# A change to a kernel

A Trainium2 kernel in Tile for eight cores. Each change is traced through the code before it is run; then its result is given, and at the end why.

## The inputs

From the reference program:

~~~python
D_MODEL = 1024
BATCH = 1
SEQ = 512
DEPTH = 2
N_MIXERS = 2
N_RWKV_LAYERS = (DEPTH + 1) // 2
N_ATTN_LAYERS = DEPTH // 2
RWKV_HEAD_SIZE = 64
RWKV_HEADS = D_MODEL // RWKV_HEAD_SIZE
RWKV_DECAY_LORA = max(32, int(round(1.8 * D_MODEL ** 0.5 / 32)) * 32)
RWKV_AAA_LORA = max(32, int(round(1.8 * D_MODEL ** 0.5 / 32)) * 32)
RWKV_MV_LORA = max(32, int(round(1.3 * D_MODEL ** 0.5 / 32)) * 32)
RWKV_GATE_LORA = max(32, int(round(0.6 * D_MODEL ** 0.8 / 32)) * 32)
RWKV_LN_EPS = 64e-5
ATTN_HEAD_DIM = 64
ATTN_HEADS = D_MODEL // ATTN_HEAD_DIM
DILATION_PAIRS = ((128, 1), (512, 4), (2048, 16))
N_GROUPS = len(DILATION_PAIRS)
BAND_BLOCK = max(w // d for w, d in DILATION_PAIRS)
NUM_BUCKETS = 32
MAX_DISTANCE = max(w for w, _ in DILATION_PAIRS)
NEG_INF = -1e30
D_FF = -(-8 * D_MODEL // (3 * 256)) * 256
RMS_EPS = 1e-6
kernel_name = "hybrid_rwkv7_dilated_attn_trunk"
~~~

The reference program's inputs, by name, type and shape, before any split over the cores:

~~~text
x: bfloat16 [1, 512, 1024]
mix_norm: bfloat16 [2, 1024]
ffn_norm: bfloat16 [2, 1024]
ffn_w_in: bfloat16 [2, 1024, 5632]
ffn_w_out: bfloat16 [2, 2816, 1024]
rwkv_mu: bfloat16 [1, 6, 1024]
rwkv_w_rkv: bfloat16 [1, 3, 1024, 1024]
rwkv_w0: bfloat16 [1, 1024]
rwkv_w1: bfloat16 [1, 1024, 64]
rwkv_w2: bfloat16 [1, 64, 1024]
rwkv_a0: bfloat16 [1, 1024]
rwkv_a1: bfloat16 [1, 1024, 64]
rwkv_a2: bfloat16 [1, 64, 1024]
rwkv_v0: bfloat16 [0, 1024]
rwkv_v1: bfloat16 [0, 1024, 32]
rwkv_v2: bfloat16 [0, 32, 1024]
rwkv_g1: bfloat16 [1, 1024, 160]
rwkv_g2: bfloat16 [1, 160, 1024]
rwkv_k_k: bfloat16 [1, 1024]
rwkv_k_a: bfloat16 [1, 1024]
rwkv_r_k: bfloat16 [1, 1024]
rwkv_ln_w: bfloat16 [1, 1024]
rwkv_ln_b: bfloat16 [1, 1024]
rwkv_w_o: bfloat16 [1, 1024, 1024]
attn_w_qkv: bfloat16 [1, 1024, 9216]
attn_q_gain: bfloat16 [1, 3, 64]
attn_k_gain: bfloat16 [1, 3, 64]
attn_w_o: bfloat16 [1, 1024, 1024]
rel_bias: bfloat16 [32, 48]
~~~

## The kernel

This version passes the check below. Parts that the changes do not touch are left out, as marked.

~~~python
import math
import ml_dtypes
import numpy as np
import concourse.bass as bass
from concourse import mybir
from concourse.kernels.custom_comms import mesh
A8 = ("core_a", "core_b", "hbm")
RG = [list(range(8))]
BF = mybir.dt.bfloat16
F32 = mybir.dt.float32
HF = mybir.dt.float16
AF = mybir.ActivationFunctionType
OP = mybir.AluOpType
AX = mybir.AxisListType
NEG = -1e30
T = 512
AGP, AGR, A2A = "R p f -> S p R f", "R p f -> S (R p) f", "R p S f -> S p R f"
# ... lines 18 to 40 left out
def _constants():
# ... lines 42 to 50 left out
    iu = (q <= c) * 1.0
# ... lines 52 to 55 left out
    cm = np.concatenate([ident, rev, ones, center, o64, r1024, su, iu, sl, i64], 1)
# ... lines 57 to 71 left out
def kernel(tc, ins, outs):
    nc = tc.nc
    V, S, G, PE = nc.vector, nc.scalar, nc.gpsimd, nc.tensor
# ... lines 75 to 78 left out
    cm_d = nc.inline_tensor(cm_np, name="cmat")
    oh_d = nc.inline_tensor(oh_np, name="onehot")
    fm_d = nc.inline_tensor(fm_np, name="fmat")
    id_d = nc.inline_tensor(np.eye(128).astype(np.float16), name="idmat")
    with (
        tc.sbuf_pool(name="sb", bufs=1) as sb,
        tc.psum_pool(name="pp", bufs=8) as pp,
        tc.tile_pool(name="dr", bufs=1, space=bass.MemoryType.DRAM) as dr,
        tc.manual_schedule(engines={mybir.EngineType.Activation, mybir.EngineType.PE, mybir.EngineType.DVE, mybir.EngineType.Pool}),
    ):
        cur = [sb]
        def tl(name, shape, dt=BF, tag=None, bufs=None, pool=None):
            return (pool or cur[0]).tile(shape, dt, name=name, tag=tag or name, bufs=bufs)
        phase = tc.sbuf_pool(name="pa", bufs=1)
        pa = phase.__enter__()
        def ps(name, shape=(128, 512), dt=F32):
            return pp.tile(list(shape), dt, name=name, tag="ps")
        def ld(t, src, eng=None):
            (eng or nc.sync).dma_start(out=t, in_=src)
        def dump(name, ap):
            if DUMP == name:
                n, w = ap.shape[0], ap.shape[1]
                d = tl("dump", [n, w])
                V.tensor_copy(out=d[:], in_=ap)
                nc.sync.dma_start(out=out[0, 0:n, 0:w], in_=d[:])
        def dump2(name, a, b):
            if DUMP == name:
                d = tl("dump", [128, 512])
                V.tensor_copy(out=d[:, 0:256], in_=a)
                V.tensor_copy(out=d[:, 256:512], in_=b)
                nc.sync.dma_start(out=out[0, 0:128, 0:512], in_=d[:])
        HS = [slice(0, 256), slice(256, 512)]
        def table(name):
            S.preload_act_table_set(name)
        LNEXP, TANH, SILU = "natural_log_exp_and_others", "exp_and_others", "silu_and_others"
        table(LNEXP)
# ... lines 115 to 121 stand in the diff
            if i == 2:
                mu = tl("mu", [128, 6, 8], pool=pa)
                ld(mu[:], ins["rwkv_mu"][0].rearrange("a (p k) -> p a k", k=8))
                g0 = tl("g0", [128, 8])
                ld(g0[:], ins["mix_norm"][0].rearrange("(p k) -> p k", k=8))
# ... lines 127 to 132 stand in the diff
        w1, a1, g1 = [tl(n, [128, 8, w], pool=pa) for n, w in (("w1", 64), ("a1", 64), ("g1", 160))]
        wr = tl("wr", [128, 3, 8, 128], pool=pa)
        def load_wr(i):
            ld(wr[:, i], ins["rwkv_w_rkv"][0, i].rearrange("(p k) n -> p k n", k=8))
        load_wr(1)
        for t, n in ((w1, "rwkv_w1"), (a1, "rwkv_a1"), (g1, "rwkv_g1")):
            ld(t[:], ins[n][0].rearrange("(p k) n -> p k n", k=8))
        load_wr(0)
        load_wr(2)
        def load_in(l):
            w = tl(f"wi{l}", [128, 2, 8, 352], pool=sb if l == 0 else None)
            for j in range(2):
                ld(w[:, j], ins["ffn_w_in"][l, :, bass.ds(pid * 352 + 2816 * j, 352)].rearrange("(k p) n -> p k n", p=128))
            return w
        def load_out(l):
            wo = tl(f"wfo{l}", [128, 3, 1024], pool=sb if l == 0 else None)
            for m in range(3):
                n = min(128, 352 - 128 * m)
                ld(wo[0:n, m], ins["ffn_w_out"][l, 128 * m:128 * m + n, :])
            return wo
        names = ("rwkv_w0", "rwkv_a0", "rwkv_k_k", "rwkv_k_a", "rwkv_r_k", "rwkv_ln_w", "rwkv_ln_b")
        vb = tl("vb", [128, 7])
        vf = tl("vecf", [128, 7], F32)
        vec = {n[5:]: vf[:, i:i + 1] for i, n in enumerate(names)}
        for i, n in enumerate(names):
            ld(vb[:, i:i + 1], ins[n][0].rearrange("(p o) -> p o", o=1))
        w2 = tl("w2", [64, 128], pool=pa)
        ld(w2[:], ins["rwkv_w2"][0])
        a2 = tl("a2", [64, 128], pool=pa)
        ld(a2[:], ins["rwkv_a2"][0])
        ld(cm[:], cm_d[:, :])
        gainf = tl("gainf", [128, 3, 8], F32)
        todo = []
        def chore(n):
            for _ in range(n):
                if todo:
                    w, gi, k = todo.pop(0)
                    V.tensor_scalar(out=w[:, :, k], in0=w[:, :, k], scalar1=gainf[:, gi, k:k + 1], scalar2=None, op0=OP.mult)
        def fold(w, gi, eng, ks=range(8)):
            for k in ks:
                eng.tensor_scalar(out=w[:, :, k], in0=w[:, :, k], scalar1=gainf[:, gi, k:k + 1], scalar2=None, op0=OP.mult)
        def const(name, val, dt=F32, shape=(128, 1)):
            t = tl(name, list(shape), dt)
            G.memset(t[:], val)
            return t
        eps6 = const("eps6", 1e-6)
        epsln = const("epsln", 64e-5)
        epskk = const("epskk", 9 * math.log(2.0))
        eps12 = const("eps12", 1e-12)
        one1 = const("one1", 1.0, BF)
        epsr = const("epsr", 1e-6 / 1024, BF, (8, 128))
        rm2 = const("rm2", 1.0, BF, (128, 512))
        G.memset(rm2[:].rearrange("p (c t) -> p c t", t=64)[:, :, 0:1], 0.0)
        cur[0] = pa
        def warm(n):
            scratch = ps("scratch")
            for _ in range(n):
                PE.matmul(scratch[:], rmask[:, 0:128], rmask[:], start=True, stop=True)
        def fill(n):
            scratch = ps("scratch", (128, 256))
            for _ in range(n):
                PE.matmul(scratch[:], rmask[:, 0:128], rmask[:, 0:256], start=True, stop=True)
        gm = tl("gm", [128, 6, 8], F32)
        G.tensor_tensor(out=gm[:], in0=mu[:], in1=g0[:].unsqueeze(1).to_broadcast([128, 6, 8]), op=OP.mult)
        gn = tl("gn", [128, 6, 8], F32)
        G.tensor_tensor(out=gn[:], in0=g0[:].unsqueeze(1).to_broadcast([128, 6, 8]), in1=gm[:], op=OP.subtract)
        g0b = tl("g0b", [128, 8, 64], HF)
        G.tensor_copy(out=g0b[:], in_=g0[:].unsqueeze(2).to_broadcast([128, 8, 64]))
        mub = [tl(f"mub{i}", [128, 8, 64], HF) for i in range(3)]
# ... lines 202 to 220 stand in the diff
            V.tensor_scalar(out=dgs[i][:], in0=idh[:], scalar1=rs0[:, i:i + 1], scalar2=None, op0=OP.mult)
        def flip(i):
            for j in range(2):
                p = trps[i, j] = ps("trp", (128, 4, 128))
                for k in range(4):
                    PE.matmul(p[:, k], xt[i][:, 4 * j + k::8], dgs[i][:], start=True, stop=True)
        def land(i, j):
            o = hT[:, 4 * j:4 * j + 4, 1 + 128 * i:129 + 128 * i]
            if j == 0:
                S.activation(out=o, in_=trps[i, j][:], func=AF.Copy)
# ... lines 231 to 254 stand in the diff
            eng.tensor_scalar(out=t[:, i, k], in0=wr[:, i, k], scalar1=gg[:, i, k:k + 1], scalar2=None, op0=OP.mult)
        def scale_w(i, eng, which=(0, 1)):
            for j in which:
                t, gg = wrs[1 - j], (gn, gm)[j]
                for k in range(8):
                    if eng is S:
                        S.activation(out=t[:, i, k], in_=wr[:, i, k], func=AF.Copy, scale=gg[:, i, k:k + 1])
                    else:
                        eng.tensor_scalar(out=t[:, i, k], in0=wr[:, i, k], scalar1=gg[:, i, k:k + 1], scalar2=None, op0=OP.mult)
        scale_w(1, S, (0,))
        scale_w(1, G, (1,))
        table(TANH)
        ho = tl("ho", [128, 8, 65], HF)
        V.tensor_copy(out=ho[:], in_=hT[:, :, bass.ds(vpid * 64, 65)])
        xx = tl("xx", [128, 8, 64], HF)
        V.tensor_tensor(out=xx[:], in0=ho[:, :, 0:64], in1=ho[:, :, 1:65], op=OP.subtract)
        hog = tl("hog", [128, 8, 64], HF)
        V.tensor_tensor(out=hog[:], in0=ho[:, :, 1:65], in1=g0b[:], op=OP.mult)
        xm = []
        for i in range(3):
            t = tl(f"xm{i}", [128, 8, 64], HF)
# ... lines 276 to 285 stand in the diff
        def lora(parts):
# ... lines 287 to 297 stand in the diff
        V.tensor_scalar(out=hv[:, 1:2], in0=vec["a0"], scalar1=0.5, scalar2=None, op0=OP.mult)
        V.tensor_scalar(out=hv[:, 2:3], in0=vec["k_a"], scalar1=0.5, scalar2=None, op0=OP.mult)
        V.tensor_scalar(out=hv[:, 3:4], in0=vec["k_a"], scalar1=-0.5, scalar2=1.0, op0=OP.mult, op1=OP.add)
        for k in range(8):
            scale_k(0, V, 0, k)
        hwa_s = tl("hwa_s", [64, 2, 64], HF)
        S.activation(out=hwa_s[:, 0], in_=pl[0][0:64, 0], func=AF.Tanh)
        S.activation(out=hwa_s[:, 1], in_=pl[0][0:64, 1], func=AF.Copy)
        sg = tl("sg", [128, 2, 64], F32)
        G.memset(sg[:], 0.0)
        S.activation(out=sg[:, 0], in_=pl[1][:, 0], func=AF.Tanh, scale=0.5)
        S.activation(out=sg[0:32, 1], in_=pl[1][0:32, 1], func=AF.Tanh, scale=0.5)
        hg_s = tl("hg_s", [128, 2, 64], HF)
        V.tensor_scalar(out=hg_s[:], in0=sg[:], scalar1=0.5, scalar2=0.5, op0=OP.mult, op1=OP.add)
        hwa = tl("hwa", [64, 8, 2, 64], HF)
        hgx = tl("hgx", [128, 8, 2, 64], HF)
        hw, ha, hga, hgb = hwa[:, :, 0], hwa[:, :, 1], hgx[:, :, 0], hgx[0:32, :, 1]
        with tc.collective(replica_groups=RG, shared_outs=[hwa[:], hgx[:]], sems=2) as cc:
            pat = "R p a f -> S p R a f"
            incs = [cc.remote_dma_broadcast_einops(d[:], s_[:], remote_sem=cc.sems[i], repeat=pat) for i, (d, s_) in enumerate(((hwa, hwa_s), (hgx, hg_s)))]
            for i, d in enumerate((hwa, hgx)):
                cc.wait_inc(cc.sems[i], incs[i], acquire=[d[:]])
        ex = tl("ex", [128, 8, 66], BF)
        G.memset(ex[:, :, 0:2], 1.0)
        scale_w(2, G)
        token = tl("token", [1, 8], HF)
        first = nc.sync.dma_start(out=token[:], in_=hgx[0:1, 0, 0, 0:8])
        cur[0] = sb
        with tc.issue_after(first.ins if hasattr(first, "ins") else first):
            gains = tl("gains", [128, 3, 8], pool=sb)
            for i, gsrc in enumerate((ins["ffn_norm"][0], ins["mix_norm"][1], ins["ffn_norm"][1])):
                ld(gains[:, i], gsrc.rearrange("(k p) -> p k", p=128))
            wi0 = load_in(0)
            g2a = tl("g2a", [128, 128], pool=pa)
            ld(g2a[:], ins["rwkv_g2"][0, 0:128])
            g2b = tl("g2b", [32, 128], pool=pa)
            ld(g2b[:], ins["rwkv_g2"][0, 128:160])
            xs = tl("xs", [128, 4, 128], pool=pa)
            ld(xs[:], x[:, bass.ds(pid * 128, 128)].rearrange("(i p) d -> p i d", p=128))
            wo0 = tl("wo0", [128, 8, 128], pool=sb)
            ld(wo0[:], ins["rwkv_w_o"][0].rearrange("(k p) n -> p k n", p=128))
            wq = tl("wq", [128, 9, 8, 128])
            for j in range(9):
                ld(wq[:, j], ins["attn_w_qkv"][0, :, bass.ds(pid * 128 + 1024 * j, 128)].rearrange("(k p) n -> p k n", p=128))
        cur[0] = pa
        def copy_s(name, p):
# ... lines 344 to 355 stand in the diff
            PE.matmul(pw[:].rearrange("p (r t) -> p r t", t=64), w2[:], hw, start=True, stop=True)
            pa_ = ps("pa")
            PE.matmul(pa_[:].rearrange("p (r t) -> p r t", t=64), a2[:], ha, start=True, stop=True)
            tw = tl("tw", [128, 512], F32, tag="xt0")
            S.activation(out=tw[:], in_=pw[:], func=AF.Tanh, scale=0.5, bias=hv[:, 0:1])
            ta = tl("ta", [128, 512], HF)
            S.activation(out=ta[:], in_=pa_[:], func=AF.Tanh, scale=0.5, bias=hv[:, 1:2])
            hk["tw"], hk["ta"] = tw, ta
        def lengths():
# ... lines 365 to 376 stand in the diff
        V.tensor_tensor_scan(out=cum[:], data0=rm2[:], data1=ldc[:], initial=0.0, op0=OP.mult, op1=OP.add)
        rnb = tl("rnb", [128, 512], F32)
        S.activation(out=rnb[:], in_=rn[:], func=AF.Ln, scale=float(2 ** 18))
        S.activation(out=rnb[:], in_=rnb[:], func=AF.Exp, scale=-0.5, bias=epskk[:])
        def c3(t):
            return t[:].rearrange("p (c t) -> p c t", t=64)
        S.activation(out=ex[:, :, 2:66], in_=c3(cum), func=AF.Exp)
        e0, e1 = ex[:, :, 1:65], ex[:, :, 2:66]
        e2 = tl("e2", [128, 512], BF)
        S.activation(out=e2[:], in_=cum[:], func=AF.Exp, scale=-1.0)
        lamc = tl("lamc", [128, 8], F32)
        S.activation(out=lamc[:], in_=c3(cum)[:, :, 63], func=AF.Exp)
        r_ = copy_s("rf", pr_)
        pv0 = ps("prkv")
        vat = [0]
        def vstep(n):
# ... lines 393 to 399 stand in the diff
        V.tensor_tensor(out=c3(at), in0=c3(kkn), in1=e0, op=OP.mult)
        av = tl("av", [128, 512], HF)
        V.tensor_scalar(out=av[:], in0=ta[:], scalar1=-0.5, scalar2=-0.5, op0=OP.mult, op1=OP.add)
        bv = tl("bv", [128, 512], HF)
        V.tensor_tensor(out=bv[:], in0=kkn[:], in1=av[:], op=OP.mult)
        bt = tl("bt", [128, 512], BF)
        V.tensor_tensor(out=bt[:], in0=bv[:], in1=e2[:], op=OP.mult)
        rk = tl("rk", [128, 512], HF)
        kco = tl("kco", [128, 512], HF)
        k2 = tl("k2", [128, 512], HF)
        kt = tl("kt", [128, 512], BF)
        rt = tl("rt", [128, 512], BF)
        def make_kt():
            V.tensor_scalar(out=kco[:], in0=ta[:], scalar1=hv[:, 2:3], scalar2=hv[:, 3:4], op0=OP.mult, op1=OP.add)
            V.tensor_tensor(out=k2[:], in0=k_[:], in1=kco[:], op=OP.mult)
            V.tensor_tensor(out=kt[:], in0=k2[:], in1=e2[:], op=OP.mult)
            G.tensor_scalar(out=rk[:], in0=k2[:], scalar1=vec["r_k"], scalar2=None, op0=OP.mult)
            G.tensor_tensor(out=rk[:], in0=rk[:], in1=r_[:], op=OP.mult)
            fold(wi0, 0, G, range(2, 8))
        def make_rt():
            V.tensor_tensor(out=c3(rt), in0=c3(r_), in1=e1, op=OP.mult)
        G.tensor_copy(out=gainf[:], in_=gains[:])
        fold(wi0, 0, G, range(2))
        def hc(hf):
            for c in range(4 * hf, 4 * hf + 4):
                for h in range(2):
                    yield slice(64 * h, 64 * h + 64), slice(64 * c, 64 * c + 64), slice(64 * c - 256 * hf, 64 * c + 64 - 256 * hf)
        def quad(p, lhs, rhs, hf, ll=False, rl=False):
            for a, b, l in hc(hf):
                PE.matmul(p[a, l], lhs[a, l if ll else b], rhs[a, l if rl else b], start=True, stop=True)
        def v3(ap):
            return ap.rearrange("p (c t) -> p c t", t=64)
        def bc(mask, n=8):
            return mask.unsqueeze(1).to_broadcast([128, n, 64])
        def masked(name, hf, pairs, mask, dt=HF):
            p = ps("p" + name)
            for j, (lhs, rhs) in enumerate(pairs):
                quad(p[:, 256 * j:256 * j + 256], lhs, rhs, hf)
            n = 256 * len(pairs)
            t = tl(f"{name}{hf}", [128, n], BF)
            V.tensor_tensor(out=v3(t[:]), in0=v3(p[:, 0:n]), in1=bc(mask, n // 64), op=OP.mult)
            return t
        def tok(name, src, dt=BF):
# ... lines 443 to 447 left out
            S.activation(out=t[:], in_=p[:], func=AF.Copy)
# ... lines 449 to 452 left out
        vstep(3)
        toks["btt"] = tok("btt", bt)
        cp, cq, tT, akT = [0, 0], [0, 0], [0, 0], [0, 0]
        for hf in H2:
            cp[hf] = masked("pN", hf, ((at, bt),), sl)[:]
            cq[hf] = masked("qT", hf, ((bt, at),), su)[:]
        vstep(4)
        for hf in H2:
            t = tl(f"tT{hf}", [128, 256], HF)
            V.tensor_tensor(out=v3(t[:]), in0=v3(cq[hf]), in1=bc(i64, 4), op=OP.add)
            tT[hf] = t[:]
        rbk = [None, None]
        held = {}
        def power(lev, hf):
            n = 512 if lev < 4 else 256
            pp2 = ps("pp2")
            quad(pp2[:, 0:256], cq[hf], cp[hf], hf, True, True)
            if lev < 4:
                quad(pp2[:, 256:512], cp[hf], cq[hf], hf, True, True)
            t = tl(f"npq{hf}", [128, 512], HF, bufs=2)
            S.activation(out=t[:, 0:n], in_=pp2[:, 0:n], func=AF.Copy)
            cp[hf], cq[hf] = t[:, 0:256], t[:, 256:512]
        def absorb(hf):
            pt = ps("pt", (128, 256))
            quad(pt[:], cp[hf], tT[hf], hf, True, True)
            nt = tl(f"nt{hf}", [128, 256], HF, bufs=2)
            V.tensor_tensor(out=nt[:], in0=pt[:], in1=tT[hf], op=OP.add)
            tT[hf] = nt[:]
        for lev in range(5):
            for hf in H2:
                if lev > 0:
                    absorb(hf)
                power(lev, hf)
            if lev == 0:
                vstep(2)
                make_kt()
            if lev == 1:
# ... lines 490 to 495 stand in the diff
            if lev == 3:
                toks["vt"] = tok("vt", v_, HF)
                rbk[0] = masked("rbk", 0, ((bt, rt), (kt, rt)), iu)
        zs = tl("zs", [128, 512], HF)
        pz = ps("pz")
        for hf in H2:
            quad(pz[:, HS[hf]], akT[hf], toks["vt"], hf, True, False)
        S.activation(out=zs[:], in_=pz[:], func=AF.Copy)
        for hf in H2:
            absorb(hf)
        toks["ktt"] = tok("ktt", kt)
        att, vt, btt, ktt = [toks[n] for n in ("att", "vt", "btt", "ktt")]
        W, U0, MT, GT, pNn, py = [[None, None] for _ in range(6)]
        def part_w(hf):
            pW = ps("pW", (128, 256))
            quad(pW[:], tT[hf], att, hf, True, False)
            W[hf] = tl(f"W{hf}", [128, 256], BF)
            S.activation(out=W[hf][:], in_=pW[:], func=AF.Copy)
            pU = ps("pU", (128, 256))
            quad(pU[:], tT[hf], zs, hf, True, False)
            U0[hf] = tl(f"U0{hf}", [128, 256], HF)
            V.tensor_copy(out=U0[hf][:], in_=pU[:])
        def part_m(hf):
            pM = ps("pM", (128, 256))
            quad(pM[:], W[hf], btt, hf, True, False)
            MT[hf] = tl(f"MT{hf}", [128, 256], BF)
            V.tensor_tensor(out=v3(MT[hf][:]), in0=v3(pM[:]), in1=bc(i64, 4), op=OP.add)
            pNn[hf] = ps("pNn", (128, 256))
            for i, (a, b, l) in enumerate(hc(hf)):
                PE.matmul(pNn[hf][a, l], btt[a, b], U0[hf][a, l], start=(i < 2), stop=False, skip_group_check=True)
                PE.matmul(pNn[hf][a, l], ktt[a, b], vt[a, b], start=False, stop=True, skip_group_check=True)
        def part_g(hf):
            pG = ps("pG", (128, 256))
            quad(pG[:], W[hf], rbk[hf], hf, True, True)
            GT[hf] = tl(f"GT{hf}", [128, 256], HF)
            V.tensor_tensor(out=GT[hf][:], in0=pG[:], in1=rt[:, HS[hf]], op=OP.add)
            py[hf] = ps("py", (128, 256))
            for i, (a, b, l) in enumerate(hc(hf)):
                l2 = slice(l.start + 256, l.stop + 256)
                PE.matmul(py[hf][a, l], U0[hf][a, l], rbk[hf][a, l], start=(i < 2), stop=False, skip_group_check=True)
                PE.matmul(py[hf][a, l], vt[a, b], rbk[hf][a, l2], start=False, stop=True, skip_group_check=True)
        def bank(c):
            return c // 4, slice(64 * (c % 4), 64 * (c % 4) + 64)
        st = {}
        def advance(c):
            f, l = bank(c)
            if c > 0:
                for h in range(2):
                    a = slice(64 * h, 64 * h + 64)
# ... lines 545 to 548 left out
        def readout(c):
            f, l = bank(c)
            for h in range(2):
                a = slice(64 * h, 64 * h + 64)
                PE.matmul(py[f][a, l], st[c][a], GT[f][a, l], start=False, stop=True, skip_group_check=True)
        gnt = {}
        def norm_a(hf):
            yb = tl("yb", [128, 256], HF, bufs=2)
            S.activation(out=yb[:], in_=py[hf][:], func=AF.Copy)
            gnt[hf] = yb
        def norm_b(hf):
# ... lines 560 to 562 left out
            S.activation(out=ysq[:], in_=pc[:], func=AF.Square)
            gnt[hf] = (pc, ysq)
        def bonus(hf):
            t = bg[:, HS[hf]]
            V.tensor_tensor(out=t, in0=pb[:, HS[hf]], in1=v_[:, HS[hf]], op=OP.mult)
            V.scalar_tensor_tensor(out=t, in0=t, scalar=vec["ln_b"], in1=gate[:, HS[hf]], op0=OP.add, op1=OP.mult)
        def norm_c(hf):
# ... lines 570 to 573 left out
            V.tensor_tensor(out=yc[:], in0=pc[:], in1=gw[:, HS[hf]], op=OP.mult)
            rl = tl("rl", [128, 256], F32, bufs=2)
            S.activation(out=rl[:], in_=pv[:], func=AF.Ln, bias=epsln[:])
            S.activation(out=rl[:], in_=rl[:], func=AF.Exp, scale=-0.5)
            gnt[hf] = (yc, rl)
        def norm_d(hf):
# ... lines 580 to 583 left out
            V.tensor_tensor(out=yo[:], in0=yn[:], in1=bg[:, HS[hf]], op=OP.add)
# ... lines 585 to 587 left out
        def send(cc, i, *pairs):
            inc = 0
            for dst, src, pat in pairs:
                kw = {"rearrange": pat} if pat == A2A else {"repeat": pat}
                inc += cc.remote_dma_broadcast_einops(dst, src, remote_sem=cc.sems[i], **kw)
            return cc, i, inc, [d for d, _, _ in pairs]
        def recv(sent):
            cc, i, inc, outs = sent
            cc.wait_inc(cc.sems[i], inc, acquire=outs)
# ... lines 597 to 599 left out
        def mix_out(name, hf, ga, w, res):
# ... lines 601 to 604 left out
            V.tensor_tensor(out=t[:], in0=p[:], in1=res, op=OP.add)
            return t
        def square(xr):
            s2 = tl("s2", [128, 256], BF, bufs=2, pool=sb)
            S.activation(out=s2[:], in_=xr[:], func=AF.Square)
# ... lines 610 to 616 left out
        def rstd(hf, sp):
# ... lines 618 to 620 left out
            S.activation(out=rs[:], in_=pr[:], func=AF.Ln, bias=eps6[:])
            S.activation(out=rs[:], in_=rs[:], func=AF.Exp, scale=-0.5)
# ... lines 623 to 646 left out
        def evac(i, o, p):
            if i % 2 == 0:
                S.activation(out=o, in_=p, func=AF.Copy)
            else:
                V.tensor_copy(out=o, in_=p)
        def ffn_out(hf, acts, wo, hook=None):
            snd = big(f"ga{hf}")
            for e in range(4):
                p = ps("pfo", (128, 2, 256))
                for d in range(2):
                    c = 128 * (2 * e + d)
                    for m, (a, n) in enumerate(acts):
                        PE.matmul(p[:, d], wo[0:n, m, c:c + 128], a[0:n], start=(m == 0), stop=(m == 2))
                evac(e, snd[:, 2 * e:2 * e + 2], p[:])
                if e == 1 and hook:
                    hook()
            return snd
        def ffn_sum(name, hf, rcv, res):
            p = ps("pfs", (128, 256))
            for k in range(8):
                PE.matmul(p[:], ident, rcv[:, k], start=(k == 0), stop=(k == 7))
            t = tl(f"xf{name}{hf}", [128, 256], HF)
            V.tensor_tensor(out=t[:], in0=p[:], in1=res[:], op=OP.add)
            return t
        yo, ga = [0, 0], [big(f"ga{hf}") for hf in H2]
        hg, sp = [big(f"hg{hf}") for hf in H2], [tl(f"sp{hf}", [8, 256], pool=sb) for hf in H2]
        bw = block([t[:] for t in ga + hg + sp], 6)
        cc = bw.__enter__()
        gate = tl("gate", [128, 512], HF)
        gw = tl("gw", [128, 512], HF)
        bg = tl("bg", [128, 512], HF)
        part_w(0)
        pg = ps("pg")
        PE.matmul(pg[:].rearrange("p (r t) -> p r t", t=64), g2a[:], hga, start=True, stop=False)
        part_m(0)
        advance(0)
# ... lines 683 to 693 stand in the diff
        readout(3)
# ... lines 695 to 709 stand in the diff
        yo[0] = norm_d(0)
        g0_ = send(cc, 0, (ga[0][:], yo[0][:], AGP))
        norm_a(1)
        fill(2)
        norm_b(1)
        fill(2)
        norm_c(1)
        bonus(1)
        yo[1] = norm_d(1)
        px = ps("px", (128, 512))
        for i in range(4):
            PE.matmul(px[:, 128 * i:128 * i + 128], xs[:, i], ident, start=True, stop=True)
        x0 = tl("x0", [128, 512], HF, pool=sb)
        S.activation(out=x0[:], in_=px[:], func=AF.Copy)
        g1_ = send(cc, 1, (ga[1][:], yo[1][:], AGP))
        recv(g0_)
        fill(9)
        x1, rs, acts, x2, s2 = [[0, 0] for _ in range(5)]
        late = {}
        def rowsum(cc, i, hf, sp):
            late[hf] = send(cc, i, (sp[hf][:], sumrow(s2[hf])[:], AGR))
        x1[0] = mix_out("a", 0, ga[0], wo0, x0[:, HS[0]])
        h0_ = send(cc, 2, (hg[0][:], x1[0][:], AGP))
        s2[0] = square(x1[0])
        fill(6)
        rowsum(cc, 3, 0, sp)
        recv(g1_)
        x1[1] = mix_out("a", 1, ga[1], wo0, x0[:, HS[1]])
        h1_ = send(cc, 4, (hg[1][:], x1[1][:], AGP))
        s2[1] = square(x1[1])
        fill(2)
        recv(h0_)
        g00 = gu_mm(0, hg[0], wi0, lambda: rowsum(cc, 5, 1, sp))
        recv(late[0])
        recv(h1_)
        recv(late[1])
# ... lines 746 to 751 left out
        with tc.issue_after(go.ins if hasattr(go, "ins") else go):
            ffw0 = wi0, load_out(0)
            oh = tl("oh", [33, 3, 512])
            ld(oh[:], oh_d[:, :, :])
            fm = tl("fm", [128, 516], F32)
            ld(fm[:], fm_d[:, :])
            tb = tl("tb", [33, 3, 2])
            G.memset(tb[32:33], 1.0)
            ld(tb[0:32], ins["rel_bias"].rearrange("b (g x) -> b g x", g=3)[:, :, bass.ds(pid * 2, 2)])
            qkg = tl("qkg", [128, 6])
            for h in range(2):
                ld(qkg[64 * h:64 * h + 64, 0:3], ins["attn_q_gain"][0].rearrange("g e -> e g"))
                ld(qkg[64 * h:64 * h + 64, 3:6], ins["attn_k_gain"][0].rearrange("g e -> e g"))
# ... lines 765 to 781 left out
        rcv = [big(f"rcv{hf}") for hf in H2]
        hg2, sp2 = [tl(f"hq{hf}", [128, 8, 256], HF) for hf in H2], [tl(f"sq{hf}", [8, 256]) for hf in H2]
        bf = block([t[:] for t in rcv + hg2 + sp2], 6)
        cc = bf.__enter__()
        r0_ = send(cc, 0, (rcv[0][:], ffn_out(0, acts[0], ffw0[1])[:], A2A))
# ... lines 787 to 791 left out
        for g in range(3):
            S.activation(out=tvs[32 * g:32 * g + 2], in_=p[32 * g:32 * g + 2], func=AF.Copy)
            ld(tvd[:, g], tvs[32 * g:32 * g + 2])
        biasr = tl("biasr", [128, 2, 512], pool=sb)
        bias = tl("bias", [128, 2, 512], pool=sb)
        for h in range(2):
            for g, (o, n) in enumerate(((0, 256), (256, 128), (384, 128))):
                v = tvd[h:h + 1, g, :]
                ld(biasr[:, h, o:o + n], bass.AP(v.tensor, v.offset, [[1, 128], [1, n]]))
# ... lines 801 to 805 left out
        x2[0] = ffn_sum("a", 0, rcv[0], x1[0])
        s2[0] = square(x2[0])
        h0_ = send(cc, 1, (hg2[0][:], x2[0][:], AGP))
        r1_ = send(cc, 3, (rcv[1][:], ffn_out(1, acts[1], ffw0[1], lambda: rowsum(cc, 2, 0, sp2))[:], A2A))
# ... lines 810 to 812 left out
        def finish_a():
            x2[1] = ffn_sum("a", 1, rcv[1], x1[1])
            late["h"] = send(cc, 4, (hg2[1][:], x2[1][:], AGP))
            s2[1] = square(x2[1])
        wo1 = tl("wo1", [128, 8, 128])
        def finish_b():
            rowsum(cc, 5, 1, sp2)
# ... lines 820 to 824 left out
            with tc.issue_after(go.ins if hasattr(go, "ins") else go):
                late["ffw1"] = load_in(1), load_out(1)
                ld(wo1[:], ins["attn_w_o"][0].rearrange("(k p) n -> p k n", p=128))
# ... lines 828 to 834 left out
        def qk_a(hf, g):
# ... lines 836 to 840 left out
            S.activation(out=s1[:], in_=p[:], func=AF.Square)
            held[hf, g] = (p, s1)
        def qk_b(hf, g):
# ... lines 844 to 849 left out
            S.activation(out=l1[:], in_=p2[:], func=AF.Ln, bias=eps12[:])
            S.activation(out=l1[:], in_=l1[:], func=AF.Exp, scale=-0.5)
            for c in range(2):
                V.scalar_tensor_tensor(out=qk[g][c][:, HS[hf]], in0=p[:, c], scalar=qkgf[:, 3 * c + g:3 * c + g + 1], in1=l1[:, c], op0=OP.mult, op1=OP.mult)
        def rcols(hf):
# ... lines 855 to 858 left out
            S.activation(out=o, in_=prc[:], func=AF.Ln, bias=eps6[:])
            S.activation(out=o, in_=o, func=AF.Exp, scale=-0.5)
        def class_rcols():
# ... lines 862 to 866 left out
            S.activation(out=o, in_=prc[:], func=AF.Ln, bias=eps6[:])
            S.activation(out=o, in_=o, func=AF.Exp, scale=-0.5)
# ... lines 869 to 885 left out
        def flip_bias():
            for h in range(2):
                p = ps("pbi")
                PE.matmul(p[:], rev, biasr[:, h], start=True, stop=True)
                V.tensor_copy(out=bias[:, h], in_=p[:])
        def logits(s, h, e):
            a = slice(64 * h, 64 * h + 64)
# ... lines 893 to 904 left out
            for j in range(2):
                z = lo if j == 0 else 0
                o = 256 * j
                V.tensor_tensor_reduce(
                    out=x_[:, o + z:o + 256], in0=p[:, o + z:o + 256], in1=bias[:, h, 256 * s + z:256 * s + 256],
                    scale=-1.0, scalar=-NEG, op0=OP.add, op1=OP.min, accum_out=stat[:, 2 * s, 0, h, 2 * e + j:2 * e + j + 1],
                )
            return x_, lo
        def expo(s, h, e, p, lo):
            x_ = tl("pexp", [128, 512], HF, bufs=3)
            for j in range(2):
                z = 256 * j + (lo if j == 0 else 0)
                S.activation(out=x_[:, z:256 * j + 256], in_=p[:, z:256 * j + 256], func=AF.Exp, scale=-1.0, bias=stat[:, 2 * s, 0, h, 2 * e + j:2 * e + j + 1], accum_out=stat[:, 2 * s, 1, h, 2 * e + j:2 * e + j + 1])
            return x_, lo
        def turn(s, h, e, x_, lo):
            pt_ = ps("ptr", (128, 512), HF)
            for j in range(lo // 128, 4):
                PE.transpose(pt_[:, 128 * j:128 * j + 128], x_[:, 128 * j:128 * j + 128], idh[:])
# ... lines 923 to 927 left out
        def lg(*ii):
            for i in ii:
                L[i] = logits(*U[i])
        def ex(*ii):
            for i in ii:
                L[i] = expo(*U[i], *L[i])
        def tr(*ii):
            for i in ii:
                L[i] = turn(*U[i], *L[i])
        def kp(*ii):
            for i in ii:
# ... lines 939 to 951 left out
        def pv_near():
            for h in range(2):
                hh = slice(64 * h, 64 * h + 64)
# ... lines 955 to 960 left out
        def pv_far(e):
            for h in range(2):
                hh = slice(64 * h, 64 * h + 64)
# ... lines 964 to 1019 left out
        po = [ps("po", (128, 2, 256)) for _ in H2]
# ... lines 1021 to 1032 left out
        V.tensor_copy(out=stat[:, 1].rearrange("p a b c -> p (a b) c"), in_=prm[0][:])
# ... lines 1034 to 1036 left out
        V.tensor_tensor(out=M[:], in0=stat[:, 0, 0], in1=stat[:, 1, 0], op=OP.min)
        ww = tl("ww", [128, 2, 2, 4], F32)
        V.tensor_tensor(out=ww[:].rearrange("p a b c -> p a (b c)"), in0=M[:].rearrange("p b c -> p (b c)").unsqueeze(1).to_broadcast([128, 2, 8]), in1=stat[:, 0:2, 0].rearrange("p a b c -> p a (b c)"), op=OP.subtract)
        S.activation(out=ww[:], in_=ww[:], func=AF.Exp)
        pos = [tl(f"pos{hf}", [128, 2, 256], F32) for hf in H2]
        for hf in H2:
            S.activation(out=pos[hf][:], in_=po[hf][:], func=AF.Copy)
        zz = tl("zz", [128, 2, 2, 4], F32)
        V.tensor_tensor(out=zz[:], in0=ww[:], in1=stat[:, 0:2, 1], op=OP.mult)
        zt = tl("zt", [128, 2, 4], F32)
        V.tensor_tensor(out=zt[:], in0=zz[:, 0], in1=zz[:, 1], op=OP.add)
        V.reciprocal(out=zt[:], in_=zt[:])
        wv = tl("wv", [128, 2, 2, 4], HF)
        V.tensor_tensor(out=wv[:].rearrange("p a b c -> p a (b c)"), in0=ww[:].rearrange("p a b c -> p a (b c)"), in1=zt[:].rearrange("p b c -> p (b c)").unsqueeze(1).to_broadcast([128, 2, 8]), op=OP.mult)
        x3, rs3, acts = [[0, 0] for _ in range(3)]
# ... lines 1052 to 1055 left out
        cc = ba.__enter__()
        gs = []
        oT = [0, 0]
        for hf in H2:
            p = ps("pwb", (128, 2, 256))
            for j in range(2):
                for h in range(2):
                    for b in range(2):
                        PE.matmul(p[64 * h:64 * h + 64, j, 128 * b:128 * b + 128], wv[:, j, h, 2 * hf + b:2 * hf + b + 1].to_broadcast([128, 64]), idh[:], start=True, stop=True)
            oo = tl("oo", [128, 2, 256], HF, bufs=2)
            V.tensor_tensor(out=oo[:], in0=p[:], in1=pos[hf][:], op=OP.mult)
            oT[hf] = tl(f"oT{hf}", [128, 256], HF)
            V.tensor_tensor(out=oT[hf][:], in0=oo[:, 0], in1=oo[:, 1], op=OP.add)
            gs.append(send(cc, hf, (ga[hf][:], oT[hf][:], AGP)))
        dump2("oT", oT[0][:], oT[1][:])
        fill(14)
        hs = []
        for hf in H2:
            recv(gs[hf])
            x3[hf] = mix_out("b", hf, ga[hf], wo1, x2[hf][:])
            hs.append(send(cc, 2 + hf, (hg3[hf], x3[hf][:], AGP)))
            s2[hf] = square(x3[hf])
        rowsum(cc, 4, 0, sp3)
        fill(2)
        recv(hs[0])
        g00 = gu_mm(0, hg3[0], ffw1[0], lambda: rowsum(cc, 5, 1, sp3))
        recv(late[0])
        recv(hs[1])
        recv(late[1])
        ba.__exit__(None, None, None)
        dump2("x3", x3[0][:], x3[1][:])
        xsel = tl("xsel", [128, 4, 128], HF)
        ld(xsel[:].unsqueeze(1), hgt[:, bass.ds(pid // 4, 1), bass.ds((pid % 2) * 4, 4), bass.ds(((pid // 2) % 2) * 128, 128)])
        rs3[0] = rstd(0, sp3[0])
        g00 = gu_ev(0, g00, rs3[0])
        g01 = gu_mm(1, hg3[0], ffw1[0], lambda: second(rs3, sp3))
        acts[0] = [act(0, 0, g00), act(0, 1, gu_ev(1, g01, rs3[0])), gate_up(0, 2, hg3[0], rs3[0], ffw1[0])]
        acts[1] = [gate_up(1, m, hg3[1], rs3[1], ffw1[0]) for m in range(3)]
        CH = tuple((128 * j, 128) for j in range(4))
        fina, finb = [tl(f"fin{j}", [128, 8, 256], BF) for j in range(2)]
        fin = [t[:, :, o:o + 128] for t in (fina, finb) for o in (0, 128)]
        rcv = [tl(f"rc{j}", [128, 8, n], HF) for j, (_, n) in enumerate(CH)]
# ... lines 1098 to 1113 stand in the diff
            p = ps("pfs", (128, w))
            for k in range(w // 128):
                PE.matmul(p[:, 128 * k:128 * k + 128], xsel[:, c // 128 + k], ident, start=(k == 0), stop=False, skip_group_check=True)
            for k in range(8):
                PE.matmul(p[:], ident, rcv[j][:, k], start=False, stop=(k == 7), skip_group_check=True)
# ... lines 1119 to 1125 stand in the diff
        for f in fs:
            recv(f)
        be.__exit__(None, None, None)
        oo_ = out[0].rearrange("(i p) (f j n) -> j f p i n", p=128, f=2, j=2)
        for j, t in enumerate((fina, finb)):
            for b in range(2):
                ld(oo_[j, b], t[:, b::2], (nc.sync, nc.scalar)[b])
        phase.__exit__(None, None, None)
~~~

## The check

Each version is built for the chip and then run in the instruction-level simulator with its race detector on. The run must end, and the outputs must be finite and agree with the reference within bounds. A version can fail by a data race, a semaphore race, a deadlock, NaN or inf, wrong values, a read of memory that it has not written, or a refusal by the build. The simulator fills memory that was never written with NaN and refuses most reads of bytes that still belong to an earlier tile. Tile gives a tile its slot at its first write; tiles of one tag take their slots in the order in which the code first writes them, while other ready work may be reordered; a deadlock over slots is found when the kernel is built.

## Change 1, to the kernel above

~~~diff
--- before.py
+++ after.py
@@ -115,7 +115,6 @@
         rmask = tl("rmask", [128, 512])
         G.memset(rmask[:], 1.0)
         idh = tl("idh", [128, 128], HF)
-        ld(idh[:], id_d[:, :])
         x = ins["x"][0]
         xt = []
         for i in range(4):
@@ -127,6 +126,8 @@
             t = tl(f"xt{i}", [128, 1024], pool=pa)
             ld(t[:], x[128 * i:128 * i + 128, :])
             xt.append(t)
+            if i == 0:
+                ld(idh[:], id_d[:, :])
         cm = tl("cm", [128, 6 * 128 + 256])
         ident, rev, bones, center, o64, r1024 = [cm[:, 128 * i:128 * i + 128] for i in range(6)]
         su, iu, sl, i64 = [cm[:, 768 + 64 * i:832 + 64 * i] for i in range(4)]
@@ -202,19 +203,19 @@
         for i in range(3):
             G.tensor_tensor(out=mub[i][:], in0=g0b[:], in1=mu[:, 3 + i].unsqueeze(2).to_broadcast([128, 8, 64]), op=OP.mult)
         warm(7)
-        ssq = tl("ssq", [128, 4], F32)
+        ssq = tl("ssq", [128, 4, 2], F32)
+        ssqb = [tl(f"ssqb{i}", [128, 1], F32) for i in range(4)]
         rs0 = tl("rs0", [128, 4], F32)
         hT = tl("hT", [128, 8, 513], HF)
         G.memset(hT[:, :, 0:1], 0.0)
         junk = [tl(f"junk{i}", [128, 1024], BF) for i in range(2)]
         def sumsq(i):
-            if i % 2 == 0:
-                S.activation(out=junk[0][:], in_=xt[i][:], func=AF.Square, scale=1.0 / 32, accum_out=ssq[:, i:i + 1])
-            else:
-                V.scalar_tensor_tensor(out=junk[1][:], in0=xt[i][:], scalar=1.0 / 1024, in1=xt[i][:], op0=OP.mult, op1=OP.mult, accum_out=ssq[:, i:i + 1])
+            S.activation(out=junk[0][:, 0:512], in_=xt[i][:, 0:512], func=AF.Square, scale=1.0 / 32, accum_out=ssq[:, i, 0:1])
+            V.scalar_tensor_tensor(out=junk[1][:, 0:512], in0=xt[i][:, 512:1024], scalar=1.0 / 1024, in1=xt[i][:, 512:1024], op0=OP.mult, op1=OP.mult, accum_out=ssqb[i][:])
+            V.tensor_scalar(out=ssqb[i][:], in0=ssqb[i][:], scalar1=1e-6, scalar2=None, op0=OP.add)
         def scales(i):
-            S.activation(out=rs0[:, i:i + 2], in_=ssq[:, i:i + 2], func=AF.Ln, bias=eps6[:])
-            S.activation(out=rs0[:, i:i + 2], in_=rs0[:, i:i + 2], func=AF.Exp, scale=-0.5)
+            S.activation(out=rs0[:, i:i + 1], in_=ssq[:, i, 0:1], func=AF.Ln, bias=ssqb[i][:])
+            S.activation(out=rs0[:, i:i + 1], in_=rs0[:, i:i + 1], func=AF.Exp, scale=-0.5)
         dgs, trps = [None] * 4, {}
         def diag(i):
             dgs[i] = tl(f"dg{i}", [128, 128], HF)
@@ -231,24 +232,24 @@
             else:
                 V.tensor_copy(out=o, in_=trps[i, j][:])
         sumsq(0)
+        scales(0)
         sumsq(1)
-        scales(0)
         diag(0)
+        flip(0)
+        scales(1)
         diag(1)
-        sumsq(2)
-        sumsq(3)
-        flip(0)
         flip(1)
         land(0, 0)
         land(0, 1)
-        scales(2)
-        diag(2)
-        diag(3)
-        flip(2)
-        flip(3)
-        for i in range(1, 4):
-            for j in range(2):
-                land(i, j)
+        for i in (2, 3):
+            sumsq(i)
+            scales(i)
+            diag(i)
+            flip(i)
+            land(i - 1, 0)
+            land(i - 1, 1)
+        land(3, 0)
+        land(3, 1)
         wrs = [tl("wrm", [128, 3, 8, 128], HF), tl("wrn", [128, 3, 8, 128], HF)]
         def scale_k(i, eng, j, k):
             t, gg = wrs[1 - j], (gn, gm)[j]
@@ -276,10 +277,9 @@
             V.tensor_tensor(out=t[:], in0=xx[:], in1=mub[i][:], op=OP.mult)
             V.tensor_tensor(out=t[:], in0=t[:], in1=hog[:], op=OP.add)
             xm.append(t)
-        def mix_proj(p, wm, wn, hooks={}):
-            for k in range(16):
-                w = wn(k) if k < 8 else wm(k - 8)
-                PE.matmul(p, w, hT[:, k % 8, 1:513] if k < 8 else hT[:, k % 8, 0:512], start=(k == 0), stop=(k == 15))
+        def mix_part(p, i, ks, hooks={}):
+            for k in ks:
+                PE.matmul(p[:], wrs[k < 8][:, i, k % 8], hT[:, k % 8, (k < 8):512 + (k < 8)], start=(k == 0), stop=(k == 15))
                 if k + 1 in hooks:
                     hooks[k + 1]()
         pl = [ps("pl", (128, 2, 64)) for _ in range(2)]
@@ -287,11 +287,8 @@
             for o, n, t, w, c in ((0, 64, xm[0], w1, 0), (1, 64, xm[1], a1, 0), (2, 128, xm[2], g1, 0), (3, 32, xm[2], g1, 128))[parts]:
                 for k in range(8):
                     PE.matmul(pl[o // 2][0:n, o % 2], w[:, k, c:c + n], t[:, k], start=(k == 0), stop=(k == 7))
-        def project(i, hooks={}):
-            p = ps("prkv")
-            mix_proj(p[:], lambda k: wrs[0][:, i, k], lambda k: wrs[1][:, i, k], hooks)
-            return p
-        pk_ = project(1, {8: lambda: lora(slice(0, 2)), 13: lambda: lora(slice(2, 4))})
+        pk_ = ps("prkv")
+        mix_part(pk_, 1, range(14), {8: lambda: lora(slice(0, 2)), 13: lambda: lora(slice(2, 4))})
         V.tensor_copy(out=vf[:], in_=vb[:])
         hv = tl("hv", [128, 4], F32)
         V.tensor_scalar(out=hv[:, 0:1], in0=vec["w0"], scalar1=0.5, scalar2=None, op0=OP.mult)
@@ -344,12 +341,14 @@
             t = tl(name, [128, 512], HF)
             S.activation(out=t[:], in_=p[:], func=AF.Copy)
             return t
+        mix_part(pk_, 1, range(14, 16))
+        for k in range(4):
+            scale_k(0, V, 1, k)
         k_ = copy_s("kf", pk_)
         kks = tl("kks", [128, 512], HF)
         V.tensor_scalar(out=kks[:], in0=k_[:], scalar1=vec["k_k"], scalar2=None, op0=OP.mult)
         sq = tl("sq", [128, 512], BF)
         V.tensor_tensor(out=sq[:], in0=kks[:], in1=kks[:], op=OP.mult)
-        scale_w(0, V, (1,))
         hk = {}
         def rates():
             pw = ps("pw")
@@ -365,12 +364,16 @@
             pk = ps("pk")
             PE.matmul(pk[:], bones, sq[:], start=True, stop=True)
             hk["pk"] = pk
-        pr_ = project(0, {2: rates, 5: lengths})
+        rates()
+        pr_ = ps("prkv")
+        mix_part(pr_, 0, range(16), {4: lengths})
         tw, ta = hk["tw"], hk["ta"]
         table(LNEXP)
         c0 = 0.5 * math.exp(-0.5)
         ldc = tl("ldc", [128, 512], F32, tag="xt1")
         V.tensor_scalar(out=ldc[:], in0=tw[:], scalar1=-c0, scalar2=-c0, op0=OP.mult, op1=OP.add)
+        for k in range(4, 8):
+            scale_k(0, V, 1, k)
         rn = tl("rn", [128, 512], F32)
         V.tensor_scalar(out=rn[:], in0=hk["pk"][:], scalar1=1e-24, scalar2=None, op0=OP.max)
         cum = tl("cum", [128, 512], F32, tag="xt2")
@@ -393,7 +396,7 @@
             for k in range(vat[0], min(16, vat[0] + n)):
                 PE.matmul(pv0[:], wrs[k < 8][:, 2, k % 8], hT[:, k % 8, (k < 8):512 + (k < 8)], start=(k == 0), stop=(k == 15))
             vat[0] += n
-        vstep(5)
+        vstep(2)
         kkn = tl("kkn", [128, 512], HF)
         V.tensor_tensor(out=kkn[:], in0=kks[:], in1=rnb[:], op=OP.mult)
         at = tl("at", [128, 512], BF)
@@ -490,6 +493,7 @@
                 vstep(2)
                 make_rt()
             if lev == 2:
+                vstep(3)
                 v_ = copy_s("vf", pv0)
                 for f in H2:
                     akT[f] = masked("akT", f, ((kt, at),), su)[:]
@@ -683,11 +687,11 @@
         part_w(1)
         PE.matmul(pg[:].rearrange("p (r t) -> p r t", t=64), g2b[:], hgb, start=False, stop=True)
         S.activation(out=gate[:], in_=pg[:], func=AF.Copy)
+        S.activation(out=gw[:], in_=pg[:], func=AF.Copy, scale=vec["ln_w"])
         advance(1)
         part_g(0)
         advance(2)
         readout(1)
-        rbk[1] = masked("rbk", 1, ((bt, rt), (kt, rt)), iu)
         part_m(1)
         advance(3)
         readout(2)
@@ -695,15 +699,15 @@
         norm_a(0)
         pb = ps("pb")
         PE.matmul(pb[:], bones, rk[:], start=True, stop=True)
-        V.tensor_scalar(out=gw[:], in0=gate[:], scalar1=vec["ln_w"], scalar2=None, op0=OP.mult)
+        rbk[1] = masked("rbk", 1, ((bt, rt), (kt, rt)), iu)
         advance(4)
         norm_b(0)
+        bonus(0)
         advance(5)
         norm_c(0)
         part_g(1)
         advance(6)
         readout(4)
-        bonus(0)
         readout(5)
         readout(6)
         readout(7)
@@ -1098,16 +1102,18 @@
         be = block([t[:] for t in rcv] + fin, 8)
         cc = be.__enter__()
         wo = ffw1[1]
-        def piece(j):
+        snds = [tl(f"snd{j}", [128, 8, w], HF) for j, (_, w) in enumerate(CH)]
+        def piece(j, ii=range(4)):
             c, w = CH[j]
-            snd = tl(f"snd{j}", [128, 8, w], HF)
-            for i in range(4):
+            snd = snds[j]
+            for i in ii:
                 p = ps("pfo", (128, 2, w))
                 for m in range(3):
                     a, n = acts[i // 2][m]
                     PE.matmul(p[:], a[0:n, 128 * (i % 2):128 * (i % 2) + 128], wo[0:n, m].rearrange("p (f c) -> p f c", f=2)[:, :, c:c + w], start=(m == 0), stop=(m == 2))
                 evac(i, snd[:, 2 * i:2 * i + 2], p[:])
-            return send(cc, j, (rcv[j][:], snd[:], A2A))
+            if ii[-1] == 3:
+                return send(cc, j, (rcv[j][:], snd[:], A2A))
         def total(j):
             recv(es[j])
             c, w = CH[j]
@@ -1119,7 +1125,9 @@
             xo = tl(f"xo{j}", [128, w], BF)
             V.tensor_copy(out=xo[:], in_=p[:])
             return send(cc, 4 + j, (fin[j], xo[:], AGP))
-        es, fs = [piece(j) for j in range(3)], []
+        piece(0, (0, 1))
+        piece(1, (0, 1))
+        es, fs = [piece(0, (2, 3)), piece(1, (2, 3)), piece(2)], []
         fs.append(total(0))
         es.append(piece(3))
         fs += [total(j) for j in (1, 2, 3)]
~~~

### Trace

1. The hunks in order, without judgement.
 - The `idh` load moves behind the `xt0` load.
 - `sumsq` splits each row tile between ScalarE (`ssq[:, i, 0:1]`) and VectorE (`ssqb[i]`), and `scales` takes one column at a time.
 - The flip and land order changes; this touches PSUM tag "ps" through the `trp` tiles.
 - `mix_proj` and `project` become `mix_part(p, i, ks, hooks)`. The `pk_` group is cut into k = 0..13 and k = 14..15.
 - `scale_w(0, V, (1,))` is removed. Two loops of `scale_k(0, V, 1, k)` replace it, k = 0..3 and k = 4..7. `rates` is called before `pr_`, and `lengths` is hooked at 4.
 - `vstep(5)` becomes `vstep(2)`, and a `vstep(3)` is added at lev 2.
 - `gw` moves to ScalarE from `pg`; `rbk[1]` moves later; `bonus(0)` moves earlier.
 - The `snd` tiles are created up front, and pieces 0 and 1 are issued in halves.

2. Does `idh` still get written before use? Its first printed use is in `diag`, `V.tensor_scalar(out=dgs[i][:], in0=idh[:], ...)`, long after the loop trip i = 0 that issues `ld(idh[:], id_d[:, :])`. The write precedes in trace order, so Tile places the wait.

3. Are the norm statistics complete? For i = 0, ScalarE sums columns 0..511 with scale 1/32, which squares to 1/1024. VectorE sums columns 512..1023 times 1/1024 into `ssqb[0]` and then adds 1e-6. `scales(0)` computes Ln(`ssq[:,0,0:1]` + `ssqb[0]`), which is Ln(mean square + 1e-6), then Exp with scale -0.5. The bias is a [128,1] SBUF fp32 operand, which ScalarE takes per partition. Trips i = 2 and 3 are identical in form. `ssq[:, i, 1]` is never written, and no printed line reads it. `diag(i)` reads `rs0[:, i:i + 1]`, and `scales(i)` comes before it for every i, 1 included.

4. Do the `trp` banks fit? `flip(0)` and `flip(1)` hold four. `land(0, 0)` and `land(0, 1)` release two before `flip(2)` takes two. `land(1, *)` follows, then `flip(3)` takes two, and the lands of 2 and 3 follow. At most four plus a warm-up scratch are live, out of eight. Each `flip(i)` comes after its `diag(i)` on the page, so PE waits on work issued earlier. No cycle appears here.

5. Is the cut `pk_` group sound? The hooks fire at k + 1 = 8 and 13, both inside range(14). k = 0 has `start`, and k = 15, in the second call, has `stop`. Between the calls PE writes only the two `pl` tiles, which have their own banks, so their start flags clear no bits of `pk_`; the PSUM page of the Trainium skill limits the clearing to the bank written. `copy_s("kf", pk_)` stands after the second call, so it reads the finished sum.

6. Which weight slice does `mix_part` read? It takes `wrs[k < 8][:, i, k % 8]`: for k = 0..7 that is `wrs[1]` ("wrn"), for k = 8..15 `wrs[0]` ("wrm"). The removed code chose the same halves, with `hT` columns 1:513 and 0:512.

7. Who writes `wrs[1][:, 0, 0..7]` before `mix_part(pr_, 0, range(16), ...)`? `scale_k(0, V, 0, k)` for k in range(8) uses `t, gg = wrs[1 - j], (gn, gm)[j]` with j = 0, so `wrs[1]`. All eight slices precede the projection.

8. Who writes `wrs[0][:, 0, 0..7]`? This needs j = 1 and i = 0. The removed `scale_w(0, V, (1,))` wrote all eight slices before `project(0, ...)`. The new code writes slices 0..3 with `for k in range(4): scale_k(0, V, 1, k)`, right after the `mix_part(pk_, 1, range(14, 16))` call. Slices 4..7 are written by `for k in range(4, 8): scale_k(0, V, 1, k)`, which stands below `mix_part(pr_, 0, range(16), {4: lengths})`, `table(LNEXP)` and the `ldc` instruction.

9. Run the projection. k = 0 reads `wrs[1][:, 0, 0]`, written. k = 3 is followed by `lengths`, whose body is the `pk` matmul only. k = 8 reads `wrs[0][:, 0, 0]` and k = 11 reads `wrs[0][:, 0, 3]`, both written. k = 12 reads `wrs[0][:, 0, 4]`. At that point in the trace nothing has written it.

10. Could another write cover these bytes? `scale_w(1, S, (0,))` and `scale_w(1, G, (1,))` fill index i = 1 only. `scale_w(2, G)` fills i = 2 only. No printed memset touches "wrm". `rates` writes `tw` and `ta` only. The `wr` loads fill the raw weights, a different tile.

11. Could Tile order the late write first? Its dependencies follow trace order, so a read followed by a write of the same bytes is a write-after-read edge: the four VectorE scalings are made to wait for matmuls k = 12..15. On every schedule these matmuls take 4 × 128 columns of "wrm" that nobody has written. The memory there is NaN fill, and the NaN would spread through `pr_` into `r_`, `rt` and `rk`.

12. Remaining places, briefly. `vstep` sums 2 + 3 + 4 + 2 + 2 + 3 = 16, and the last call precedes `copy_s("vf", pv0)`. `gw` reads `pg` after the `stop=True` matmul, with a [128,1] scale, legal for ScalarE. `rbk[1]` is made before `part_g(1)`, its first reader, since `part_m(1)` does not read it. `bonus(0)` follows `pb` and `gate`, and precedes `norm_d(0)`, which reads `bg`.

13. The final pieces: `piece(0, (0, 1))` returns nothing and is not kept, and `piece(0, (2, 3))` ends with ii[-1] = 3 and sends. So `es` has three sends in order 0, 1, 2 before `total(0)`, each on its own semaphore, with all eight columns of `snd` filled first. Nothing fails there.

14. Weighing: the split scaling of the r-projection weights places slices 4..7 after their reader. It is certain on every schedule and met early. NaN in the outputs would be its consequence, but the first fault is the read of memory never written. The forecast is failure by that read, with NaN as the alternative way it may be reported.

Verdict before the run: it reads memory that it has not written, or goes out of bounds (chance of passing: 3 in 100).

### Result

The version read memory that it had not written, or went out of bounds.

~~~text
concourse.bass_interp.WorkerFailure: Worker process crashed during simulation: 1 (exit code 1), 2 (exit code 1), 3 (exit code 1), 4 (exit code 1), 5 (exit code 1), 6 (exit code 1), 7 (exit code 1), 8 (exit code 1)
Worker 1 raised RuntimeError: Attempt to read data for sbuf tensor wrm_275 (id: 50) accessed memory that's uninitialized
(The other workers' errors are in this exception's `raised`, and on stderr.)
~~~

## Trying a fix

Steps 8 to 10 found this fault. The tensor `wrm_275` in the message is the tile "wrm", `wrs[0]`, whose slices `[:, 0, 4]` to `[:, 0, 7]` are scaled too late. A repair can place that loop before `mix_part(pr_, 0, range(16), {4: lengths})`.

~~~diff
--- before.py
+++ after.py
@@ -350,4 +350,6 @@
         sq = tl("sq", [128, 512], BF)
         V.tensor_tensor(out=sq[:], in0=kks[:], in1=kks[:], op=OP.mult)
+        for k in range(4, 8):
+            scale_k(0, V, 1, k)
         hk = {}
         def rates():
@@ -373,6 +375,4 @@
         ldc = tl("ldc", [128, 512], F32, tag="xt1")
         V.tensor_scalar(out=ldc[:], in0=tw[:], scalar1=-c0, scalar2=-c0, op0=OP.mult, op1=OP.add)
-        for k in range(4, 8):
-            scale_k(0, V, 1, k)
         rn = tl("rn", [128, 512], F32)
         V.tensor_scalar(out=rn[:], in0=hk["pk"][:], scalar1=1e-24, scalar2=None, op0=OP.max)
~~~

All eight slices of `wrs[0][:, 0]` are now written before k = 8 reads the first, so Tile makes the matmuls wait for the scalings. The loop needs only `wr` and `gm`, both ready earlier, so no cycle arises, and no tile or bank is added. The remaining risk is a second fault that the crash hid, above all in the left-out lines around the moved `rbk[1]` or in the final pieces; steps 12 and 13 found none. Chance of passing: 88 in 100.

The patched version passed the check.

The pass confirms that the late loop was the cause and that no second fault stood behind it in this check; the patched version was not run on a chip. The patch cures the fault and keeps both loops. It gives up having `ldc` ahead of the last four scalings on VectorE. A cut of the chain at k = 12, with `ldc` and then the loop between the two parts, could keep that order; no run tested it. No run tested the other hunks alone.

## Why change 1 failed

The rule is that dependencies follow the order in which the code issues instructions, as step 11 says. A write issued below its reader becomes a write that waits for the read, and no semaphore can bring it forward.

In the kernel before the change, `scale_w(0, V, (1,))` filled all eight slices before `project(0, ...)`.

A chip would be harmed too (not run): the code makes the matmuls multiply whatever bytes lie there, so `pr_` is wrong.

The trace in hindsight. The forecast was right. Step 9 decided it, step 10 ruled out other writers of the slices, and step 11 the hope that the late write would come first. These deciding steps hold in what they say of "wrm".

Two sentences of the trace are false, and neither touches the verdict. Step 5 says that between the two calls PE writes the `pl` tiles; the hooks issue those matmuls inside the first call, and between the calls no printed PE instruction stands. Step 10 says that `rates` writes `tw` and `ta` only; its matmuls also write the PSUM tiles `pw` and `pa_`, though still nothing of "wrm".

The result settles the doubt in step 14: the refused read came first, and no NaN was reported. The patched version passed, so the check found no second fault, in line with steps 12 and 13.

To carry over. When one block of scalings is cut into loops placed around a matmul chain, list for each k of the chain the slice it reads and the line above that writes it, since a write issued later only waits for the read.
